# A change to a kernel

A Trainium2 kernel in raw Bass. Each change is traced through the code before it is run; then its result is given, and at the end why.

## The inputs

From the reference program:

~~~python
D_MODEL = 1024
BATCH = 1
SEQ = 256
DEPTH = 1
CTX_LEN = 256
GRID_W = 64
FOURIER_W = 512
FOURIER_GROUPS = 8
RWKV_W = D_MODEL - FOURIER_W
HEAD = 64
N_HEADS = RWKV_W // HEAD
N_DIR = 2
DECAY_RANK = 64
ICLR_RANK = 64
GATE_RANK = 128
D_FF = 2816
RWKV_PROJ_W = 3 * RWKV_W + N_DIR * DECAY_RANK + N_DIR * ICLR_RANK + GATE_RANK
PROJ_W = FOURIER_W + RWKV_PROJ_W
NORM_EPS = 1e-6
GN_EPS = 64e-5
KK_EPS = 1e-12
N_META = 16
Q_BLOCK = 128
EPS = 1e-6
A_HEADS = 8
A_HEAD_DIM = 64
A_QK_WIDTH = A_HEADS * 2 * A_HEAD_DIM
A_V_WIDTH = A_HEADS * 2 * A_HEAD_DIM
B_HEADS = 8
B_KV_HEADS = 2
B_GROUP = B_HEADS // B_KV_HEADS
B_HEAD_DIM = 128
B_Q_WIDTH = B_HEADS * B_HEAD_DIM
B_KV_WIDTH = B_KV_HEADS * B_HEAD_DIM
ROPE_THETA = 10000.0
SPLITS = (A_QK_WIDTH, A_QK_WIDTH, A_V_WIDTH, B_Q_WIDTH, B_KV_WIDTH, B_KV_WIDTH, D_MODEL, D_MODEL)
IN_WIDTH = sum(SPLITS)
N_EXPERTS = 16
EXPERT_FF = 512
CAPACITY_FACTOR = 2
_drawn_inputs = setup_inputs
def setup_inputs(seed=0):
    out = dict(first_inputs(seed))
    for name, value in second_inputs(seed + 1).items():
        if name != "x":
            out[name + "_2"] = value
    return out
def setup_inputs(seed=0):
    import zlib
    import numpy as np
    out = dict(_drawn_inputs(seed))
    spreads = {}
    factors = {'c_ctx': 2.788,
     'decay_w2': 8.0,
     'iclr_a2': 4.795,
     'k_k': 5.703,
     'k_a': 3.854,
     'gn_g': 5.808,
     'gn_b': 6.207,
     'fourier_g': 3.351,
     'ffn_conv_b': 4.426,
     'g_mix_2': 2.984,
     'lambda_q1_2': 8.0,
     'lambda_k1_2': 2.685,
     'g_subln_2': 4.588,
     'g_qnorm_2': 8.0,
     'g_knorm_2': 8.0,
     'g_ffn_2': 3.752}
    for name, (base, spread) in spreads.items():
        noise = np.random.default_rng([zlib.crc32(name.encode()), seed]).standard_normal(out[name].shape)
        drawn = base * np.exp(spread * noise) if base else spread * noise
        out[name] = jnp.asarray(drawn.astype(out[name].dtype))
    for name, factor in factors.items():
        out[name] = (out[name] * factor).astype(out[name].dtype)
    return out
~~~

## The kernel

This version passes the check below. Parts that the changes do not touch are left out, as marked.

~~~python
from contextlib import ExitStack
import math
import numpy as np
import concourse.bass as bass
from concourse import mybir
ALU = mybir.AluOpType
ACT = mybir.ActivationFunctionType
AX = mybir.AxisListType.X
F32 = mybir.dt.float32
P = 128
D = 1024
KD = D // P
TX = 256
TC = 256
TB = TX + TC
FW = 512
RW = 512
HEAD = 64
NJ = RW // P
C = 64
DFF = 2816
NG = DFF // P
GRID = 64
ROWS = TX // GRID
EPS = 1e-6
GN_EPS = 64e-5
KK_EPS = 1e-12
LOG_DECAY = math.exp(-0.5)
META = 16
L = META + TX
QC = ((0, 128), (128, 128), (256, 16))
TAIL, TAIL_HEADS = 32, 4
AH = 8
BH = 8
QK_NORM = 12
V_TURN = 25
NE = 16
EFF = 512
CAP = 2 * L // NE
SLOTS = 64
LAM_INIT = 0.8 - 0.6
IN1_ORDER = (4, 2, 3, 1, 0)
IN2_ORDER = (6, 7, 8, 4, 5, 0, 1, 2, 3, 9, 10, 11, 12)
W_OUT, W_UP, W_DOWN, W_IN2, W_B, W_A, W_OUT2, W_END = 9, 11, 22, 28, 41, 43, 45, 47
ADA_BLOCKS = (0, 1, 3, 4)
FIRST_IN, W_IN = 2, 5
N_ADA = len(ADA_BLOCKS)
FIRST_CHUNKS = 3
RAW_IN = 3
BUSY_BEFORE_TOP, BUSY_BESIDE_TOP = 1, 5
BLOCK_PIECES = 8
LATE_PAIRS = 12
LATE_BUFFER = (3, 4, 0, 1, 2, 3, 4, 0, 1, 2, 0, 1)
LATE_BEFORE = {6: (0, 5), 7: (5, 12)}
COND_TURNED = 1
RAW_UP = 2
PIECE = 256
RING = 4
ESLOTS = 9
WBLK = 4096
def block_columns(b):
    return 384 if b == FIRST_IN else 512
def block_rows(b):
    return 6 if b in (W_DOWN + 2, W_DOWN + 5) else 8
def constant_tables():
    t = {}
    i = np.arange(P)
    t["ident"] = np.eye(P)
    t["ones"] = np.ones((P, P))
    t["pick"] = (i[:, None] % 32 == np.arange(2)[None, :]).astype(float)
    t["headones"] = (i[:, None] // 64 == i[None, :] // 64).astype(float)
    t["eye"] = (i[:, None] % 64 == np.arange(64)[None, :]).astype(float)
    row, col = i[:, None] % 64, np.arange(64)[None, :]
    same_8 = row // 8 == col // 8
    strict = [row < col, row > col]
    t["near"] = np.concatenate([-1.0 * (m & same_8) for m in strict], axis=1)
    t["far"] = np.concatenate([-1.0 * (m & ~same_8) for m in strict], axis=1)
    t["gram"] = np.concatenate([np.concatenate([m, m | (row == col)], axis=1) for m in strict], axis=1).astype(float)
    for d in range(2):
        tok = np.arange(TB) % C
        t[f"keep{d}"] = np.tile((tok != (0 if d == 0 else C - 1)).astype(float), (P, 1))
    head = np.zeros((P, 30))
    head[:64, 14] = head[64:, 15] = 1.0
    t["head_rows"] = head
    g = FW // 8
    cc = np.arange(g)
    ang = 2 * np.pi * np.outer(cc, cc) / g
    for name, f in (("chan_cos", np.cos), ("chan_sin", np.sin)):
        m = np.zeros((P, P))
        m[:64, :64] = m[64:, 64:] = f(ang)
        t[name] = m
    tt = np.arange(TX)
# ... lines 93 to 165 left out
    def wait(self, engine, until=None):
# ... lines 167 to 189 left out
def two_blocks(nc, dram, out):
    with ExitStack() as ctx:
# ... lines 192 to 203 left out
        ring = [whole.take(WBLK) for _ in range(RING)]
        consts = whole.take(NCONST)
        whole.at = max(whole.at, RING * WBLK + CONST["headones"][0] + 3 * D + EFF)
# ... lines 207 to 264 left out
        ms = Places(mem, ring_at, ring_at + RING * WBLK)
# ... lines 266 to 268 left out
        FIRST, SECOND, THIRD = slice(0, C), slice(C, 2 * C), slice(2 * C, 3 * C)
# ... lines 270 to 274 left out
        B1, B2, B3, B4, Q, A2I = (ms.take(*pair) for _ in range(6))
        AO = A2I
# ... lines 277 to 282 left out
        at_gap = Places(mem, RING * WBLK + NCONST, RING * WBLK + CONST["headones"][0] + 3 * D + EFF)
# ... lines 284 to 344 left out
        at_tables = Places(mem, RING * WBLK + CONST["headones"][0], RING * WBLK + CONST["headones"][0] + 3 * D + EFF)
# ... lines 346 to 358 left out
        at_consts = Places(mem, RING * WBLK + CONST["headones"][0],
                           RING * WBLK + CONST["headones"][0] + 3 * D + EFF)
# ... lines 361 to 369 left out
        own_slots = [me.take(WBLK) for _ in range(ESLOTS - RING)]
        eslots = own_slots[0:3] + [ring[3], own_slots[3], ring[0], ring[1], own_slots[4], ring[2]]
        hid = me.take(EFF)
        sqq8 = Places(mem, RING * WBLK + CONST["headones"][0], total).take(KD, L)
# ... lines 374 to 376 left out
        row_sums = at_end.take(2, 2)
        row_bias = at_end.take(2)
        row_root = at_end.take(2)
        row_scale = at_end.take(2)
        sg = Places(mem, arena - KD * TB, arena)
        selA = sg.take(2, NE, SLOTS)
        router = sg.take(KD, NE)
        hgate = sg.take(EFF)
        logit = sg.take(3, NE)
        aff = sg.take(3, NE)
        rstat = sg.take(8)
        top8 = sg.take(8)
        last8 = sg.take(8)
        RN, SUMS = NE, 64
        router_pad = sg.take(KD, RN)
        exp_probe = sg.take(1)
        token_root = sg.take(3)
        token_scale = sg.take(3)
        raw = rt2
        at_selA = Places(mem, arena - KD * TB, arena - KD * TB + 2 * NE * SLOTS)
        xsT = [sg.take(KD, 4, CAP), at_selA.take(KD, 4, CAP)]
        last_use = {}
        for n, b in enumerate(ADA_BLOCKS):
            last_use[b] = ("mod_rows", n + 1)
        last_use[FIRST_IN] = ("proj", FIRST_CHUNKS)
        dense = {"proj": (W_IN, W_OUT), "wout": (W_OUT, W_UP), "up": (W_UP, W_DOWN), "proj2": (W_IN2, W_B),
                 "branch_b": (W_B, W_A), "branch_a": (W_A, W_OUT2), "wout2": (W_OUT2, W_END)}
        for name, (b0, b1) in dense.items():
            n = FIRST_CHUNKS if name == "proj" else 0
            for b in range(b0, b1):
                n += block_columns(b) // P
                last_use[b] = (name, n)
        for n in range(6):
            last_use[W_DOWN + n] = ("down_read", n + 1)
        use = {b: S("ring%d" % (b % RING)) for b in range(RING)}
        def load_block(sp, b, free=True):
            if b >= RING and free:
                sp.wait_ge(S(last_use[b - RING][0]), last_use[b - RING][1])
# ... lines 415 to 422 stand in the diff
            return sum(BLOCK_PIECES if n in (W_OUT, W_OUT + 1) else 1 for n in range(b % RING, b + 1, RING))
        def have_block(engine, b):
            engine.wait_ge(use[b % RING], 16 * pieces_until(b))
        def block_view(b):
            n = block_rows(b) * block_columns(b)
            return ring[b % RING][:, 0:n].rearrange("p (k c) -> p k c", k=block_rows(b))
        def by_pair(b, width):
            return bank(b)[:, 0:NJ * width].rearrange("p (j c) -> p j c", j=NJ)
        block = ctx.enter_context(nc.Block())
        NORMS = {"norm1": (0, 0), "four": (1, 8), "norm2": (2, 12), "gmix": (3, 20), "final1": (4, 20),
                 "gffn": (5, 37)}
        META_SQUARES, FINAL_SQUARES = 21, 21
        HEAD_NORMS = {"qk": 0, "oa": 10}
        ROUTED = {"sums": 1, "logits": 2, "rows_turned": 4, "aff_turned": 5, "late_rows_turned": 7, "places_turned": 8}
        def routed(name, i=0):
            return S("routed_by_tensor"), ROUTED[name] + i
        PREPARED = {"squares_added": 0, "early_mod": KD - 1, "early_coefs": KD}
        def prepared(name, n):
            return S("prepared"), PREPARED[name] + n
        MIX = {"bonus": 0, "far_gate": 4, "centred": 6, "var": 10, "near_gate": 11, "factor": 13}
        def mix_sums(name, n):
            return S("mix_sums"), MIX[name] + n
        SCALAR_SINGLES = ("four_mean", "var_root", "lam_exp", "sums_kept", "logits_exp")
        def scalar_single(name):
            return S("scalar_singles"), SCALAR_SINGLES.index(name) + 1
        BY_VECTOR = {"logits_kept": 1, "aff": 2, "places": 3, "sel": 4, "selA": 6}
        VECTOR_SINGLES = ("cond_cleared", "ka_rest", "mean_mixed")
        def vector_single(name):
            return S("vector_singles"), VECTOR_SINGLES.index(name) + 1
        def by_vector(name, i=0):
            return S("routed_by_vector"), BY_VECTOR[name] + i
        def norm_root(name):
            return S("norm_roots"), NORMS[name][0] + 1
        STEPS = TB // C
        READ_FROM = 4
        JOBS = {"prep_made": (("removalsT", "removals", "A2", "A2T", "A4", "Q1", "W8", "M", "MT", "M2", "M2T", "turned",
# ... lines 459 to 471 stand in the diff
                "chain_kept_by_scalar": (("X1_kept", "X3_kept", "for_state0", "for_state1", "state0"),) * 2,
                "chain_kept_by_vector": (("X2_kept", "for_values0", "for_values1", "state1"),) * 2}
        def turns_of(name):
            return S([k for k, jobs in JOBS.items() if name in jobs[1]][0])
        def jobs_of(jobs, s):
            return [name for name in jobs[s >= READ_FROM] if s < STEPS - 1 or name != "keys_kept"]
        def turn(name, s):
            jobs = [jobs for jobs in JOBS.values() if name in jobs[1]][0]
            earlier = sum(len(jobs_of(jobs, n)) for n in range(s))
            return turns_of(name), earlier + jobs_of(jobs, s).index(name) + 1
        def columns(s):
            return FIRST if s < READ_FROM else BOTH if s < STEPS - 1 else SECOND
        def width_of(s):
            return columns(s).stop - columns(s).start
        def columns_after(s):
            return slice(columns(s).start + C, columns(s).stop + C)
        def spread_bank(s, d):
            return CHAIN if d == 0 or s < STEPS - 1 else 2
        STEPS = TB // C
        EARLY_KEYS = 3 * NJ
        def keys_staged(s, d):
            return S("keys_staged"), EARLY_KEYS + 6 * s + 3 * (d + 1)
        def each_direction(name, s, d):
            return S(name), 2 * s + d + 1
        def each_reading(name, s):
            return S(name), s - READ_FROM + 1
        def chunk_at(s, d):
            return 64 * (s if d == 0 else 3 - s if s < 4 else 11 - s)
        ROWS_BY_SCALAR = {"squares": 1, "last_squares": 3, "root": 4, "scaled": 7}
        ROWS_BY_VECTOR = {"bias": 1, "scale": 3, "out": 4, "last_scale": 5, "last_out": 6}
        def rows_by_scalar(name, i=0):
            return S("rows_by_scalar"), ROWS_BY_SCALAR[name] + i
        def rows_by_vector(name):
            return S("rows_by_vector"), ROWS_BY_VECTOR[name]
        def row_bank(t, half):
            return 4 + 2 * t + half
        def attended_bank(hd):
# ... lines 509 to 533 left out
        def prep_bank(s, i):
            return (4 if s == 0 else 0) + 2 * i
        CHAIN = 4
        SIDE = 6
        def over_banks(b, width):
            return ps[:, b:b + 2, 0:NJ * width].rearrange("p d (j c) -> p d j c", j=NJ)
        @block.sync
        def _(sp):
# ... lines 542 to 545 left out
            def load_late(n):
                use = LATE_BUFFER[n]
                if n >= 2:
                    sp.wait_ge(S("late_ada%d" % (n % 2)), 16 * (n // 2))
                if use in LATE_BUFFER[:n]:
                    sp.wait_ge(S("late_made"), 2 * (max(m for m in range(n) if LATE_BUFFER[m] == use) + 1))
                else:
                    sp.wait_ge(S("mod_rows"), N_ADA)
                sp.dma_start(late_ada[use].rearrange("p n k -> p (n k)"), dram["late_ada"][n])\
                    .then_inc(S("late_ada%d" % (n % 2)), 16)
            for b in range(W_OUT):
                if b == W_IN:
                    sp.dma_start(decay_w, dram["decay_w2"]).then_inc(S("tables_in"), 16)
                if b in LATE_BEFORE:
                    for n in range(*LATE_BEFORE[b]):
                        load_late(n)
                if b == W_OUT - 1:
                    sp.wait_ge(S("late_made"), 2 * LATE_PAIRS)
                load_block(sp, b)
                if b == W_IN:
                    sp.dma_start(iclr_w, dram["iclr_a2"]).then_inc(S("lora_in"), 16)
                    sp.dma_start(consts[:, first:], dram["consts"][:, first:]).then_inc(S("lora_in"), 16)
                    sp.dma_start(gate_w, dram["gate_g2"]).then_inc(S("lora_in"), 16)
            sp.wait_ge(S("kk_recip"), NJ)
            def place_values(s):
                if s == 0:
                    sp.wait_ge(S("proj"), 19)
                    sp.wait_ge(S("values_kept"), 4)
                elif s == 1:
                    sp.wait_ge(S("keys_staged"), EARLY_KEYS)
                else:
                    sp.wait_ge(*turn("state_made", s - 2))
                    if s - 2 >= READ_FROM:
                        sp.wait_ge(*each_reading("y_made", s - 2))
                for d in range(2):
                    for hp, rows in ((0, LOW), (1, HIGH)):
                        sp.dma_start(VS[s % 2][VALUES[d], d, hp, :, :], VT[chunk_at(s, d) // C][rows, :, :])\
                            .then_inc(S("values_placed%d" % (s % 2)), 16)
            for s in range(STEPS):
                place_values(s)
            def load_expert(n, half):
                part = slice(half * WBLK // 2, (half + 1) * WBLK // 2)
                sp.dma_start(eslots[n % ESLOTS][:, part], dram["experts"][n, :, part]).then_inc(S("expert%d_%d" % (n % ESLOTS, half)), 16)
            for b in range(W_OUT, W_END):
# ... lines 590 to 601 stand in the diff
                if b >= W_OUT + 2:
                    load_block(sp, b, free=b >= W_OUT + RING)
                if b == W_UP + 2:
                    sp.wait_ge(S("wout"), KD)
                    for n in range(4):
                        sp.dma_start(last_ada[:, 2 * n:2 * n + 2, :].rearrange("p n k -> p (n k)"),
                                     dram["late_ada"][LATE_PAIRS + n]).then_inc(S("late_ada0"), 16)
                if b == W_OUT2 - 1:
                    sp.wait_ge(S("attended"), 16)
                    load_expert(0, 0)
                    load_expert(0, 1)
                    load_expert(1, 0)
                    load_expert(1, 1)
            FIRST_FREE = {2: ("head_sums", HEAD_NORMS["oa"] + AH), 3: last_use[W_OUT2 - 2],
                          4: ("branch_a_steps", 2 * KD), 5: last_use[W_OUT2 - 1], 6: last_use[W_OUT2],
                          7: ("wout2", KD), 8: last_use[W_OUT2 + 1]}
            for n in range(2, 6 * (NE // 2), 2):
                both = ((n, 0), (n, 1), (n + 1, 0), (n + 1, 1)) if n % 6 < 4 else ((n, 0), (n + 1, 0), (n, 1), (n + 1, 1))
                for m, half in both:
                    if m in FIRST_FREE:
                        sp.wait_ge(S(FIRST_FREE[m][0]), FIRST_FREE[m][1])
                    else:
                        before = m - ESLOTS
                        sp.wait_ge(S(("gate", "up_e", "down_e")[before % 6 // 2]), 2 * (before // 6) + half + 1)
                    load_expert(m, half)
            for t in range(2):
                sp.wait_ge(*rows_by_vector(("out", "last_out")[t]))
                if t == 1:
                    sp.wait_ge(*rows_by_scalar("scaled"))
                sp.dma_start(out[t], rows_out[:, t, :]).then_inc(S("out_written"), 16)
            sp.wait_ge(S("out_written"), 2 * 16)
        @block.tensor
        def _(pe):
            mm = nc.tensor.matmul
            def norm_sums(name, sq, chunks, n, b):
                for c in range(chunks):
                    norm_sum(name, sq, c, chunks, n, b)
# ... lines 639 to 758 left out
            def token_spectrum(j, t):
                if t == 0:
                    pe.wait_ge(S("spectrum_kept"), 4)
                    if j == 0:
                        waits(0, "reads_kept", "gram_kept")
                    if j >= 1:
                        waits(j - 1, "state0", "state1")
                for part, table in ((0, "tok_cos%d"), (1, "tok_sin%d")):
                    last = mm(bank(SIDE)[:, 0:TX], spectrum[:, t, j, part * P:(part + 1) * P], cst(table % t),
                              start=t == 0 and part == 0, stop=t == 1 and part == 1)
                if t == 1:
                    last.then_inc(S("mixed"), 1)
            def waits(s, *names):
                for name in names:
                    pe.wait_ge(*turn(name, s))
            def heads(b, width, lhs, rhs, crossed=True):
                out = over_banks(b, width)
                for j in range(NJ):
                    for hp in (LOW, HIGH):
                        mm(out[hp, 0, j], lhs[hp, 0, j], rhs[hp, 0, j], start=True, stop=True)
                    for hp, to in ((LOW, HIGH), (HIGH, LOW)) if crossed else ((LOW, LOW), (HIGH, HIGH)):
                        last = mm(out[to, 1, j], lhs[hp, 1, j], rhs[hp, 1, j], start=True, stop=True)
                return last
            def product(name, b, lhs, rhs, width=C, crossed=True):
                heads(b, width, lhs, rhs, crossed).then_inc(turns_of(name), 1)
            def removals(s):
                keys, reads = KX[s % 2][:, :, :, FIRST], RX[s % 2]
                for d in range(2):
                    pe.wait_ge(*keys_staged(s, d))
                    pe.wait_ge(*each_direction("reads_staged", s, d))
                if s == 0:
                    pe.wait_ge(S("values_kept"), 4)
                elif s == 1:
                    pe.wait_ge(S("spectrum_kept"), 4)
                else:
                    waits(s - 1, "M4T_kept")
                if s < READ_FROM:
                    product("removalsT", prep_bank(s, 0), keys, reads[:, :, :, BOTH], 2 * C)
                else:
                    product("removalsT", prep_bank(s, 0), keys, reads[:, :, :, FIRST])
            def other_removals(s):
                keys, reads = KX[s % 2][:, :, :, FIRST], RX[s % 2]
                if s >= 2:
                    waits(s - 1, "gram_kept", "reads_kept")
# ... lines 803 to 810 stand in the diff
                waits(s, "A2_kept", "A2T_kept")
                product("A4", prep_bank(s, 0), B4, B3)
            def part_of_near(s):
                waits(s, "A4_kept", "Q0_kept")
                product("Q1", prep_bank(s, 0), B4, Q)
            def turned_keys(s):
                if s >= READ_FROM:
                    pe.wait_ge(*each_reading("own_reads_staged", s))
                    product("keys_turned", prep_bank(s, 1), KX[s % 2][:, :, :, FIRST],
                            RX[s % 2][:, :, :, columns_after(s)], width_of(s))
            def inverse_of_near(s):
                waits(s, "Q1_kept", "A2_raised")
                product("W8", prep_bank(s, 0), A2I, B3)
            def far_part(s):
                waits(s, "W8_kept", "far_kept")
                if s < STEPS - 1:
                    waits(s, "keys_kept")
                if s < READ_FROM:
                    product("M", prep_bank(s, 0), W8, WR[:, :, :, BOTH], 2 * C)
                else:
                    product("M", prep_bank(s, 0), W8, WR[:, :, :, FIRST])
                    waits(s, "GU_kept")
                product("MT", prep_bank(s, 1), WR[:, :, :, FIRST], W8)
            def squares_of_far(s):
                waits(s, "M_kept", "MT_kept")
                if s < READ_FROM:
                    waits(s, "X0_kept")
                product("M2", prep_bank(s, 0), B1, B2)
                product("M2T", prep_bank(s, 1), B2, B1)
            def turned(s):
                if s >= READ_FROM:
                    waits(s, "M2_kept")
                    product("X0", prep_bank(s, 0), W8, WR[:, :, :, columns_after(s)], width_of(s))
                waits(s, "M2T_kept")
                product("turned", prep_bank(s, 1), RX[s % 2][:, :, :, FIRST], KX[s % 2][:, :, :, C:3 * C], 2 * C)
            def fourths_of_far(s):
                waits(s, "M2_kept", "M2T_kept")
                if s >= READ_FROM:
                    waits(s, "X0_kept")
                product("M4T", prep_bank(s, 0), B3, B4)
            def solve(s, name, lhs, rhs, crossed=True):
                product(name, CHAIN, lhs, rhs[:, :, :, columns(s)], width_of(s), crossed)
            def first_factor(s):
                waits(s, "X0_kept", "M4T_kept")
                if s - 1 >= READ_FROM:
                    pe.wait_ge(S("y_kept"), 2 * (s - READ_FROM))
                solve(s, "X1", M4TI, X0)
            def second_factor(s):
                waits(s, "X1_kept", "M2T_raised")
                solve(s, "X2", M2TI, XB)
            def third_factor(s):
                waits(s, "X2_kept", "MT_raised")
                solve(s, "X3", MTI, X0, crossed=False)
            def spread_solution(s, d):
                if d == 0:
                    waits(s, "X3_kept", "reads_kept", "gram_kept")
                elif s < STEPS - 1:
                    waits(s, "for_state0", "for_values0")
# ... lines 869 to 880 left out
                last.then_inc(turns_of("spread%d" % d), 1)
            def state(s):
                waits(s, "for_state0", "for_state1", "for_values0", "for_values1")
                if s == 0:
                    pe.wait_ge(S("state_cleared"), 2)
                else:
                    waits(s - 1, "state0", "state1")
# ... lines 888 to 892 left out
                for r in range(2):
                    for j in range(NJ):
                        for d in range(2):
                            at = (r * NJ + j) * C
                            last = mm(bank(SIDE)[STATE[d], at:at + C], KF[:, d, r, j, FIRST], VS[s % 2][:, d, r, j, :],
                                      start=True, stop=True)
                last.then_inc(turns_of("state_made"), 1)
            def read_out(s):
                waits(s, "for_state1", "for_values1")
                waits(s - 1, "state0", "state1")
# ... lines 903 to 942 left out
            for i in range(1, STEPS + 1):
# ... lines 944 to 972 left out
                elif i == NJ + 1:
                    waits(i - 2, "state0", "state1")
# ... lines 975 to 982 left out
                if i - 1 >= READ_FROM:
# ... lines 984 to 1019 left out
            have_block(pe, W_OUT)
            for j in range(2):
                for kc in range(NJ):
                    mm(bank(j)[:, 0:TX], block_view(W_OUT)[:, kc, j * P:(j + 1) * P], four[:, kc, :],
# ... lines 1024 to 1337 left out
        def bc(ap, *shape):
            return ap.to_broadcast(list(shape))
        def per_channel(cols, n, width):
            return bc(cols.rearrange("p (n o) -> p n o", o=1), P, n, width)
# ... lines 1342 to 1344 left out
        def _(act):
            A = nc.scalar.activation
            act.dma_start(params, dram["params"]).then_inc(S("params_in"), 16)
            def norm(name, src, sq, chunks, n, b, rt, eps, wait=None, width=D):
                for c in range(chunks):
                    if wait:
                        wait(c)
                    A(sq[:, c, 0:n], src[:, c, 0:n], ACT.Square).then_inc(S("norm_squares"), 1)
                if name == "norm1":
                    act.wait_ge(S("mod_turned"), COND_TURNED)
                    for b0 in range(2):
                        A(cond_rows[:, b0 * 512:(b0 + 1) * 512], bank(b0), ACT.Copy).then_inc(S("cond_act"), 1)
                act.wait_ge(S("norm_sums"), NORMS[name][0] + 1)
                A(rt[:, 0:n], bank(b)[:, 0:n], ACT.Sqrt, scale=1.0 / width, bias=eps).then_inc(S("norm_roots"), 1)
            act.wait_ge(S("cond_in"), 16)
            act.wait_ge(*vector_single("cond_cleared"))
            A(cond_act[:, :, 0:2], cond, ACT.Silu).then_inc(S("cond_act"), 1)
            act.wait_ge(S("tokens_in"), 16)
            norm("norm1", tokens, squares, KD, TB, 7, root, EPS)
            for n in range(N_ADA):
                act.wait_ge(S("mod_rows"), n + 1)
                if n >= 2:
                    act.wait_ge(S("mod_turned"), COND_TURNED + n - 1)
                A(mod_rows[:, n % 2, :], bank(4 + n % 2), ACT.Copy).then_inc(S("mod_rows_kept"), 1)
                for c in (2 * n, 2 * n + 1):
                    for half in range(2):
                        act.wait_ge(S("h_scaled"), 2 * c + half + 1)
                        x = h[:, c, half * TC:(half + 1) * TC]
                        A(x, x, ACT.Identity, bias=mod[:, c, 1 - half:2 - half]).then_inc(S("h_ready"), 1)
            def decays(s, d):
                t = chunk_at(s, d)
                if s >= 1:
                    act.wait_ge(*keys_staged(s - 1, d))
                    act.wait_ge(*each_direction("reads_staged", s - 1, d))
                if s - 1 >= READ_FROM:
                    act.wait_ge(*each_reading("own_reads_staged", s - 1))
                A(EC[d], cum[:, d, :, t:t + C], ACT.Exp, scale=-LOG_DECAY)
                A(EI[:, d], cum[:, d, :, t:t + C], ACT.Exp, scale=LOG_DECAY).then_inc(S("decays"), 1)
            def keep(s, name, dst, src, scale=1.0):
                A(dst, src, ACT.Copy, scale=scale).then_inc(turns_of(name), 1)
# ... lines 1385 to 1391 stand in the diff
                act.wait_ge(*turn("A2", s))
                keep(s, "A2_kept", B3, over_banks(prep_bank(s, 0), C))
            def keep_part_of_near(s):
                act.wait_ge(*turn("Q1", s))
                act.wait_ge(*turn("A2_raised", s))
                keep(s, "Q1_kept", B3, over_banks(prep_bank(s, 0), C))
                if READ_FROM <= s < STEPS - 1:
                    act.wait_ge(*turn("keys_turned", s))
                    keep(s, "keys_kept", WR[:, :, :, SECOND], over_banks(prep_bank(s, 1), 2 * C)[:, :, :, FIRST])
            def keep_inverse(s):
                act.wait_ge(*turn("W8", s))
                keep(s, "W8_kept", W8, over_banks(prep_bank(s, 0), C))
            def keep_far(s):
                act.wait_ge(*turn("M", s))
                made = over_banks(prep_bank(s, 0), 2 * C if s < READ_FROM else C)
                keep(s, "M_kept", B2, made[:, :, :, FIRST])
                if s < READ_FROM:
                    keep(s, "X0_kept", X0[:, :, :, FIRST], made[:, :, :, SECOND])
            def keep_turned(s):
                if s >= READ_FROM:
                    act.wait_ge(*turn("X0", s))
                    keep(s, "X0_kept", X0[:, :, :, columns(s)], over_banks(prep_bank(s, 0), width_of(s)))
                act.wait_ge(*turn("turned", s))
                made = over_banks(prep_bank(s, 1), 2 * C)
                A(GR[:, :, 1, :], made[:, 0, :, SECOND], ACT.Copy)
                A(GR[LOW, :, 2, :], made[HIGH, 1, :, FIRST], ACT.Copy)
                keep(s, "reads_kept", GR[HIGH, :, 2, :], made[LOW, 1, :, FIRST])
            def keep_far_square(s):
                act.wait_ge(*turn("M2", s))
                keep(s, "M2_kept", B3, over_banks(prep_bank(s, 0), C))
            def keep_factor(s, name, scale=1.0):
                act.wait_ge(*turn(name, s))
                keep(s, name + "_kept", XB[:, :, :, columns(s)], over_banks(CHAIN, width_of(s)), scale)
            def keep_spread(s, d):
                act.wait_ge(*turn("spread%d" % d, s))
                made = over_banks(spread_bank(s, d), width_of(s))
                keep(s, "for_state%d" % d, KF[STATE[d], d, :, :, columns(s)], made[STATE[d]])
            def keep_state(s):
                act.wait_ge(*turn("state_made", s))
                keep(s, "state0", VS[(s + 1) % 2][HIGH, 0].rearrange("p r j c -> p (r j c)"), bank(SIDE)[HIGH, :])
            def keep_read(s):
                act.wait_ge(S("y_made"), s - READ_FROM + 1)
# ... lines 1434 to 1528 left out
            for i in range(1, STEPS + 1):
# ... lines 1530 to 1564 left out
                if READ_FROM <= i - 1 < STEPS - 2:
# ... lines 1566 to 1761 left out
        def _(dve):
# ... lines 1763 to 1784 left out
            early_b = bc(prm("ada_b", 0, 16).rearrange("p (a c o) -> p a c o", a=2, o=1), P, 2, KD, 2)
            norm1_g = per_channel(prm("norm1_g", 0, KD), KD, 2)
            for n in range(N_ADA):
# ... lines 1788 to 1792 left out
                made = stt(out=coef1[:, two, :], in0=early[:, 1, two, :], scalar=1.0, in1=norm1_g[:, two, :], op0=ALU.add,
                           op1=ALU.mult)
                made.then_inc(S("prepared"), 1)
# ... lines 1796 to 1817 left out
                ts(kk[:, j, :], k[:, j, :], prm("k_k", j), None, ALU.mult).then_inc(S("kk_scaled"), 1)
            def unit_key(j):
                dve.wait_ge(S("kk_root"), j + 1)
                if j >= 1:
                    dve.wait_ge(S("kk_unit"), j)
                V_.reciprocal(rstd, kk_root[j]).then_inc(S("kk_recip"), 1)
                dve.wait_ge(S("kk_recip"), j + 1)
                tt(kk[:, j, :], kk[:, j, :], rstd, ALU.mult).then_inc(S("kk_unit"), 1)
            def decay_sums(d):
                dve.wait_ge(S("lora_taken"), 7 + d)
                dve.wait_ge(S("lora_in"), 48)
                for j in range(NJ):
                    x, keep = cum[:, d, j, :], cst("keep%d" % d)
                    if d == 1:
                        x, keep = x[:, ::-1], keep[:, ::-1]
                    last = V_.tensor_tensor_scan(x, keep, x, 0.0, ALU.mult, ALU.add)
                last.then_inc(S("sums"), 1)
            def masked(dst, src, mask):
                return tt(dst, src, bc(mask, P, 2, NJ, mask.shape[3]), ALU.mult)
            near = cst("near").rearrange("p (d o c) -> p d o c", d=2, o=1)
            grams = cst("gram").rearrange("p (d o c) -> p d o c", d=2, o=1)
            eye = bc(cst("eye").rearrange("p (d j c) -> p d j c", d=1, j=1), P, 2, NJ, C)
            def stage_reads(s):
                for d in range(2):
                    t = chunk_at(s, d)
                    if s >= 2:
                        dve.wait_ge(*turn("spread%d" % d, s - 2))
                    dve.wait_ge(*each_direction("decays", s, d))
                    tt(RX[s % 2][:, d, :, FIRST], kk[:, :, t:t + C], EP[d], ALU.mult).then_inc(S("reads_staged"), 1)
            def stage_own_reads(s):
                for d in range(2):
                    t = chunk_at(s, d)
                    last = tt(RX[s % 2][:, d, :, THIRD], r[:, :, t - TC:t - TC + C], EC[d], ALU.mult)
                last.then_inc(S("own_reads_staged"), 1)
            def keep(s, name, dst):
                dve.wait_ge(*turn(name, s))
                V_.tensor_copy(dst, over_banks(prep_bank(s, 1), C)).then_inc(turns_of(name + "_kept"), 1)
            def keep_raised(s, name, i, dst):
# ... lines 1856 to 1863 stand in the diff
                masked(B1, over_banks(prep_bank(s, 1), C), near[:, ::-1]).then_inc(turns_of("A_kept"), 1)
            def keep_keys(s):
                dve.wait_ge(*(turn("keys_kept", s) if s < STEPS - 1 else turn("keys_turned", s)))
                masked(WR[:, :, :, THIRD], over_banks(prep_bank(s, 1), width_of(s))[:, :, :, width_of(s) - C:],
                       grams[:, :, :, SECOND]).then_inc(turns_of("GU_kept"), 1)
            def keep_grams(s):
                dve.wait_ge(*turn("reads_kept", s))
                made = over_banks(prep_bank(s, 1), 2 * C)
                tt(GR[:, :, 0, :], made[:, 0, :, FIRST], bc(grams[:, 1, :, FIRST], P, NJ, C), ALU.mult)
                for rows, to in ((LOW, HIGH), (HIGH, LOW)):
                    last = tt(GR[to, :, 3, :], made[rows, 1, :, SECOND], bc(grams[rows, 0, :, FIRST], 64, NJ, C), ALU.mult)
                last.then_inc(turns_of("gram_kept"), 1)
            def keep_factor(s):
                dve.wait_ge(*turn("X2", s))
                V_.tensor_copy(X0[:, :, :, columns(s)], over_banks(CHAIN, width_of(s))).then_inc(turns_of("X2_kept"), 1)
            def keep_spread(s, d):
                dve.wait_ge(*turn("spread%d" % d, s))
                rows = VALUES[d]
                made = over_banks(spread_bank(s, d), width_of(s))
                if s < STEPS - 1:
                    last = V_.tensor_copy(KF[rows, d, :, :, FIRST], made[rows, :, :, FIRST])
                if s >= READ_FROM:
                    last = tt(KF[rows, d, :, :, SECOND], made[rows, :, :, width_of(s) - C:],
                              bc(grams[rows, d:d + 1, :, SECOND], 64, 2, NJ, C), ALU.mult)
                last.then_inc(turns_of("for_values%d" % d), 1)
            def add_read(s):
                dve.wait_ge(S("y_made"), s - READ_FROM + 1)
                dve.wait_ge(S("y_kept"), 4)
                for d in range(2):
                    t = chunk_at(s, d) - TC
                    tt(y[:, 0, :, t:t + C],
                       bank(CHAIN)[:, d * NJ * C:(d + 1) * NJ * C].rearrange("p (j c) -> p j c", j=NJ),
                       y[:, 1 - d, :, t:t + C], ALU.add).then_inc(S("y_kept"), 1)
            def keep_state(s):
                dve.wait_ge(*turn("state_made", s))
                V_.tensor_copy(VS[(s + 1) % 2][LOW, 1].rearrange("p r j c -> p (r j c)"), bank(SIDE)[LOW, :])\
                    .then_inc(turns_of("state1"), 1)
# ... lines 1901 to 1942 left out
            for i in range(STEPS):
# ... lines 1944 to 1948 left out
                if i >= 1:
                    dve.wait_ge(*turn("M2T_raised", i - 1))
                keep(i, "A2T", B4)
# ... lines 1952 to 1954 left out
                if i >= READ_FROM:
# ... lines 1956 to 1958 left out
                dve.wait_ge(*turn("Q0_kept", i))
                keep(i, "MT", B1)
# ... lines 1961 to 1965 left out
                keep(i, "M2T", B4)
# ... lines 1967 to 1971 left out
                if READ_FROM <= i + 1 < STEPS:
# ... lines 1973 to 2144 left out
            def maxima_and_weights(i):
                un, old = (units[i] if i < len(units) else None), (units[i - 2] if i >= 2 else None)
                if un:
# ... lines 2148 to 2150 left out
                    if un.diff:
                        slope = (cst2("slopes")[:, un.head // TAIL_HEADS:un.head // TAIL_HEADS + 1] if un.tail
                                 else -2.0 ** (-8.0 * (un.head + 1) / AH) * HEAD ** 0.5)
                        dist = bc(cst2("dist%d" % un.tile)[:, :].rearrange("p (o t) -> p o t", o=1), P, 2, L)
# ... lines 2155 to 2217 left out
            for rows, t0, t1 in parts:
                tt(logit[0:rows, t0:t1, :], made_logits(rows, t0, t1),
                   bc(rstat[0:rows, t0:t1].rearrange("p (t o) -> p t o", o=1), rows, t1 - t0, NE), ALU.subtract)\
# ... lines 2221 to 2232 left out
            for rows, t0, t1 in parts:
                last = tt(aff[0:rows, t0:t1, :], aff[0:rows, t0:t1, :],
                          bc(rstat[0:rows, 3 + t0:3 + t1].rearrange("p (t o) -> p t o", o=1), rows, t1 - t0, NE),
# ... lines 2236 to 2264 left out
            for e0, e1 in ((0, 4), (4, NE)):
                tt(sel[:, :, e0:e1, :], bc(place[:, :, e0:e1, :], P, 2, e1 - e0, CAP), bc(slot, P, 2, e1 - e0, CAP),
# ... lines 2267 to 2269 left out
            tt(selA[:, :, :, 0:CAP], sel, bc(aff[:, 0:2, :].rearrange("p t (e o) -> p t e o", o=1), P, 2, NE, CAP),
# ... lines 2271 to 2299 left out
        def _(pool):
# ... lines 2301 to 2315 left out
            eye = bc(cst("eye").rearrange("p (d j c) -> p d j c", d=1, j=1), P, 2, NJ, C)
            far = bc(cst("far").rearrange("p (d o c) -> p d o c", d=2, o=1), P, 2, NJ, C)
            def put_eyes(b):
                for d in range(2):
                    G.tensor_copy(KX[b][:, d, :, (THIRD, SECOND)[d]], bc(one_eye, P, NJ, C))
            def stage_keys(s):
                for d in range(2):
                    t = chunk_at(s, d)
                    if s >= 2:
                        pool.wait_ge(*turn("spread%d" % d, s - 2))
                    keys, last_token = KX[s % 2][:, d], C - 1 if d == 0 else 0
                    pool.wait_ge(*each_direction("decays", s, d))
                    n(tt(keys[:, :, FIRST], iclr[:, d, :, t:t + C], EI[:, d], ALU.mult))
                    n(tt(keys[:, :, (SECOND, THIRD)[d]], kd[d][:, :, t:t + C], EI[:, d], ALU.mult))
                    n(tt(RX[s % 2][:, d, :, SECOND], bc(one_eye, P, NJ, C),
                         bc(EC[d][:, :, last_token:last_token + 1], P, NJ, C), ALU.mult))
            def raise_one(s, name, dst, src, ready):
                pool.wait_ge(*turn(ready, s))
                tt(dst, src, eye, ALU.add).then_inc(turns_of(name), 1)
# ... lines 2335 to 2338 left out
            for i in range(STEPS):
                raise_one(i, "Q0_kept", Q, B1, "A_kept")
                pool.wait_ge(*turn("removalsT_copied", i))
                tt(WR[:, :, :, FIRST], AO, far, ALU.mult).then_inc(turns_of("far_kept"), 1)
                pool.wait_ge(*turn("far_kept", i))
                raise_one(i, "A2_raised", A2I, B3, "A2_kept")
# ... lines 2345 to 2349 left out
                raise_one(i, "MT_raised", MTI, B1, "MT_kept")
                if i == 0:
                    stage_keys(1)
                raise_one(i, "M2T_raised", M2TI, B4, "M2T_kept")
# ... lines 2354 to 2395 left out
def laid_out(i):
# ... lines 2397 to 2408 left out
    opening.update(zip([FIRST_IN] + list(range(W_IN, W_OUT)), [blocks_of(i["w_in"][0], 8, 512)[n] for n in IN1_ORDER]))
    blocks = ([opening[b] for b in range(W_OUT)] + blocks_of(i["w_out"][0], 8, 512)
# ... lines 2411 to 2450 left out
~~~

## The check

Each version is built for the chip and then run in the instruction-level simulator with its race detector on. The run must end, and the outputs must be finite and agree with the reference within bounds. A version can fail by a data race, a semaphore race, a deadlock, NaN or inf, wrong values, a read of memory that it has not written, or a refusal by the build. The simulator fills memory that was never written with NaN and refuses most reads of bytes that still belong to an earlier tile.

## Change 1, to the kernel above

~~~diff
--- before.py
+++ after.py
@@ -415,8 +415,8 @@
             n = block_rows(b) * block_columns(b)
             sp.dma_start(ring[b % RING][:, 0:n], dram["weights"][b, :, 0:n]).then_inc(use[b % RING], 16)
         def load_piece(sp, b, i):
-            if i >= 1:
-                sp.wait_ge(use[b % RING], 16 * (pieces_until(b - RING) + i))
+            if i >= 2:
+                sp.wait_ge(use[b % RING], 16 * (pieces_until(b - RING) + i - 1))
             part = slice(i * WBLK // BLOCK_PIECES, (i + 1) * WBLK // BLOCK_PIECES)
             sp.dma_start(ring[b % RING][:, part], dram["weights"][b, :, part]).then_inc(use[b % RING], 16)
         def pieces_until(b):
@@ -459,13 +459,13 @@
                                "M4T"),
                               ("removalsT", "removals", "A2", "A2T", "A4", "Q1", "keys_turned", "W8", "M", "MT", "M2",
                                "M2T", "X0", "turned", "M4T")),
-                "prep_kept_by_scalar": (("removalsT_copied", "keys_kept", "A2_kept", "Q1_kept", "W8_kept", "M_kept",
+                "prep_kept_by_scalar": (("backward_copied", "removalsT_copied", "keys_kept", "A2_kept", "Q1_kept", "W8_kept", "M_kept",
                                          "X0_kept", "M2_kept", "reads_kept"),
-                                        ("removalsT_copied", "A2_kept", "Q1_kept", "keys_kept", "W8_kept", "M_kept",
+                                        ("backward_copied", "removalsT_copied", "A2_kept", "Q1_kept", "keys_kept", "W8_kept", "M_kept",
                                          "M2_kept", "X0_kept", "reads_kept")),
-                "prep_kept_by_vector": (("AT_kept", "A_kept", "A2T_kept", "A4_kept", "MT_kept", "M2T_kept", "M4T_kept",
+                "prep_kept_by_vector": (("forward_kept", "AT_kept", "A_kept", "A2T_kept", "A4_kept", "MT_kept", "M2T_kept", "M4T_kept",
                                          "gram_kept"),
-                                        ("AT_kept", "A_kept", "A2T_kept", "A4_kept", "GU_kept", "MT_kept", "M2T_kept",
+                                        ("forward_kept", "AT_kept", "A_kept", "A2T_kept", "A4_kept", "GU_kept", "MT_kept", "M2T_kept",
                                          "M4T_kept", "gram_kept")),
                 "prep_kept_by_pool": (("Q0_kept", "far_kept", "A2_raised", "MT_raised", "M2T_raised"),) * 2,
                 "chain_made": (("X1", "X2", "X3", "spread0", "spread1", "state_made"),) * 2,
@@ -590,12 +590,11 @@
                 if b == W_OUT:
                     sp.wait_ge(*turn("M2T", STEPS - 1))
                     sp.wait_ge(*turn("MT_raised", STEPS - 1))
-                    load_piece(sp, W_OUT, 0)
+                    for i in range(BLOCK_PIECES):
+                        load_piece(sp, W_OUT, i)
                     sp.wait_ge(*turn("M4T", STEPS - 1))
                     sp.wait_ge(*turn("M2T_raised", STEPS - 1))
-                    load_piece(sp, W_OUT + 1, 0)
-                    for i in range(1, BLOCK_PIECES):
-                        load_piece(sp, W_OUT, i)
+                    for i in range(BLOCK_PIECES):
                         load_piece(sp, W_OUT + 1, i)
                 elif b == W_OUT + 2:
                     sp.wait_ge(*turn("spread1", STEPS - 1))
@@ -803,8 +802,7 @@
                 product("removals", prep_bank(s, 1), reads[:, :, :, FIRST], keys)
             def squares_of_near(s):
                 waits(s, "A_kept", "AT_kept")
-                if s < READ_FROM:
-                    waits(s, "keys_kept")
+                waits(s, "keys_kept" if s < READ_FROM else "removalsT_copied")
                 product("A2", prep_bank(s, 0), B1, B2)
                 product("A2T", prep_bank(s, 1), B2, B1)
             def fourths_of_near(s):
@@ -1385,7 +1383,9 @@
             def keep_removalsT(s):
                 act.wait_ge(*turn("removalsT", s))
                 made = over_banks(prep_bank(s, 0), 2 * C if s < READ_FROM else C)
-                keep(s, "removalsT_copied", AO, made[:, :, :, FIRST])
+                keep(s, "backward_copied", AO[:, 1], made[:, 1, :, FIRST])
+                act.wait_ge(*turn("forward_kept", s))
+                keep(s, "removalsT_copied", AO[:, 0], made[:, 0, :, FIRST])
                 if s < READ_FROM:
                     keep(s, "keys_kept", WR[:, :, :, SECOND], made[:, :, :, SECOND])
             def keep_square(s):
@@ -1856,8 +1856,11 @@
                 dve.wait_ge(*turn(name, s))
                 tt(dst, over_banks(prep_bank(s, i), C), eye, ALU.add).then_inc(turns_of(name + "_kept"), 1)
             def keep_removals(s):
-                dve.wait_ge(*turn("removalsT_copied", s))
-                masked(B2, AO, near).then_inc(turns_of("AT_kept"), 1)
+                dve.wait_ge(*turn("removalsT", s))
+                made = over_banks(prep_bank(s, 0), 2 * C if s < READ_FROM else C)
+                tt(B2[:, 0], made[:, 0, :, FIRST], bc(near[:, 0], P, NJ, C), ALU.mult).then_inc(turns_of("forward_kept"), 1)
+                dve.wait_ge(*turn("backward_copied", s))
+                tt(B2[:, 1], AO[:, 1], bc(near[:, 1], P, NJ, C), ALU.mult).then_inc(turns_of("AT_kept"), 1)
                 dve.wait_ge(*turn("removals", s))
                 if s >= 1:
                     dve.wait_ge(*turn("MT_raised", s - 1))
~~~

### Trace

1. The diff, in its order.
 - `load_piece`: the throttle moves from `i >= 1`, target base+i, to `i >= 2`, target base+i-1. It touches `use[b % RING]`, ring slots 1 and 2, and blocks 9 and 10.
 - `JOBS`: adds "backward_copied" to the scalar list and "forward_kept" to the vector list.
 - SP at `W_OUT`: all eight pieces of block 9 are issued before the waits on "M4T" and "M2T_raised", then all eight pieces of block 10.
 - `squares_of_near`: adds a wait on "removalsT_copied" for s >= 4.
 - `keep_removalsT`: one copy becomes two, by direction, into `AO[:, 1]` and then `AO[:, 0]`.
 - `keep_removals`: the vector engine reads PSUM direction 0 directly, then `AO[:, 1]`. It writes the two halves of B2.

2. Job counts. `turn` counts positions in the list. The scalar engine issues backward_copied and then removalsT_copied, followed in `keep_removalsT` by keys_kept for s < 4. For later s, the printed A2, Q1 and keys order matches the second list. The vector engine issues forward_kept, then AT_kept, then the masked A_kept. Each new name has one increment per s in both tuples. At s = 0, backward_copied is 1 and removalsT_copied is 2, and forward_kept is 1 and AT_kept is 2. The counts agree.

3. PSUM banks of the split. `over_banks` takes `ps[:, b:b + 2, ...]`, so the direction index is the bank. With width 128, 4 × 128 = 512 fp32 fills one 2 KiB bank. At s = 0 `prep_bank(0, 0)` is 4: scalar reads bank 5 (direction 1) while vector reads bank 4. Could scalar reach bank 4 while vector is still there? `act.wait_ge(*turn("forward_kept", s))` precedes the second copy. At s = 1 the banks are 0 and 1, with the same order; at s = 7 the width is 64, still one bank per direction. The Trainium skill on PSUM says that two engines on different banks run clean, so no conflict arises here.

4. Could the two engines wait in a circle? Vector's first multiply waits only on "removalsT", and scalar's first copy the same. Scalar's second needs forward_kept, and vector's second needs backward_copied, each the other's first instruction. No cycle exists.

5. Shapes of the new operands. `near` is [P, 2, 1, C], so `near[:, 0]` is [P, 1, C], broadcast to [P, 4, 64]. `made[:, 0, :, FIRST]` and `B2[:, 0]` are [P, 4, 64]. There is one PSUM input and one SBUF input, both legal for the vector engine.

6. Does the earlier write of B2 hit an old reader? At s = 1 the removalsT increment is counted after "M4T" of s = 0 in the one list of tensor jobs. M2 and M2T, the readers of B2, precede it, and the skill states that matmuls complete in program order. The scalar write M_kept of s-1 was awaited before M2. At s = 7 the wait on M4T_kept of s = 6 gives the same. AO is overwritten by pool's A2_raised only after far_kept and A2_kept; A2 needs AT_kept, so the vector read of `AO[:, 1]` is finished. B2 and AO are ordered.

7. A2 overwrites `prep_bank(s, 0)`. For s < 4 the tensor engine waits keys_kept, the last read. For s >= 4 AT_kept does not cover scalar's copy of direction 0, but the added removalsT_copied does; vector's read lies before AT_kept. That gap is closed.

8. Semaphore values of `load_piece`. For b = 9 the slot is 1. `pieces_until(5)` covers n = 1, 5, each 1 piece: base 2, value 32. Piece 0 goes out with no wait, piece 1 likewise. At i = 2 the wait is 16 × (2 + 2 - 1) = 48. Two DMAs are then in flight on `use[1]`, able to bring it to 64.

9. Question: is 48 met by piece 0 alone? Each DMA adds 16 as separate engine completions. The skill's DMA page states that two DMAs in flight on one semaphore can fill each other's count, so a threshold for the first can pass from a mixture. Eight increments of piece 0 plus eight of piece 1 reach 48 while neither has landed. Issue order on SP does not help, since the same page says completion is not FIFO per issuing engine.

10. Middle trip, i = 4: four pieces have been issued and the wait is 16 × 5 = 80, so at least two of them may have increments outstanding. Last trip, i = 7: the wait is 16 × 8 = 128, with seven pieces issued and a possible 144. Block 10 in slot 2 has base `pieces_until(6)` = 2 and repeats the pattern. In the old code i = 1 waits for 48 with only piece 0 issued, so each wait was the full sum of everything in flight. Here no wait from i = 2 on is a full sum.

11. Does a later wait repair this? `have_block(pe, W_OUT)` waits for 16 × 10 = 160, the full total, so the weights read are complete. The throttle waits themselves remain ambiguous. Nothing else orders piece i-1's increments against the wait that targets piece i-2.

12. The moved pieces. Pieces 1 to 7 of block 9 formerly followed "M4T" and "M2T_raised"; now they follow only "M2T" and "MT_raised". They write 512 fp32 each of slot 1, over the region that `ms` carves into. Tenants such as KX, RX or W8 there could still be read by "X0" or "turned" of s = 7. The layout lines 267 to 274 are left out, so which buffers lie in slot 1 cannot be settled. A data race is possible here but not shown.

13. Weighing. The direction split closes: its riskiest access, vector reading direction 0 of PSUM beside the scalar engine, is covered by the forward_kept wait and the added removalsT_copied wait. The moved loads are an open possibility. The throttle fault is certain on every schedule: with two DMAs unfinished on one semaphore, a partial threshold can be met by different increments. The forecast is a semaphore race on `use[1]`, first at the wait for 48.

Verdict before the run: it fails with a semaphore race (chance of passing: 12 in 100).

### Result

The version failed with a semaphore race.

~~~text
SemaphoreRace: SP (I-157) waits for semaphore $101 ring1 >= 48, which can be met by SP (I-154) (incremented it to 48) and also by SP (I-155) (incremented it to 64): on hardware the wait may pass after either.
~~~

## Trying a fix

Steps 8 and 9 found this fault: SP's wait I-157 is the one at `i` = 2 of block 9, `use[1]` is $101 ring1, and I-154 and I-155 are pieces 0 and 1. Each wait must count every piece issued; waiting once per pair keeps two in flight.

~~~diff
--- before.py
+++ after.py
@@ -416,6 +416,6 @@
             sp.dma_start(ring[b % RING][:, 0:n], dram["weights"][b, :, 0:n]).then_inc(use[b % RING], 16)
         def load_piece(sp, b, i):
-            if i >= 2:
-                sp.wait_ge(use[b % RING], 16 * (pieces_until(b - RING) + i - 1))
+            if i >= 2 and i % 2 == 0:
+                sp.wait_ge(use[b % RING], 16 * (pieces_until(b - RING) + i))
             part = slice(i * WBLK // BLOCK_PIECES, (i + 1) * WBLK // BLOCK_PIECES)
             sp.dma_start(ring[b % RING][:, part], dram["weights"][b, :, part]).then_inc(use[b % RING], 16)
~~~

Waits at `i` = 2, 4 and 6 now ask for 64, 96 and 128, the full sum issued on each ring semaphore, so either piece of a pair may finish first. `have_block` still asks for 160, and no new semaphore is spent. The main risk is a data race hidden so far: pieces 1 to 7 of block 9 precede the "M4T" wait, and the layout of slot 1 is left out. The existing waits before piece 0 likely cover that whole slot. Chance of passing: 66 in 100.

The patched version passed the check.

The check confirms the full-sum waits, and the pass shows no data race from the moved loads; no chip ran the patched version. The forecast's cover for slot 1 was a guess at left-out layout lines. The patch cures the ambiguous wait. It gives up an overlap at `i` = 2, 4 and 6: the second piece of a pair must now also finish before the next pair is issued. "Each wait must count every piece issued" is too strong: an uncounted increment ordered after the counted ones, or after the wait, is safe.

## Why change 1 failed

The rule is that, among DMAs sharing a semaphore, an increment which a wait leaves uncounted must be ordered after the wait or after the increments that it counts. The Trainium skill's DMA page gives the mechanism: DMAs sharing a semaphore fill each other's count. Before the change, each wait from `i >= 1` was the full sum of what had been issued.

From the printed lines a chip would likely lose nothing. The wait is only a throttle, the pieces write disjoint `part` slices, and the reader's `have_block(pe, W_OUT)` waits for the full total.

The trace in hindsight. Steps 8 and 9 decided it and hold, and step 10 recounts correctly for the later trips. Step 11 also holds: the full total keeps the weights whole, while the throttle waits stay ambiguous. Step 12 left the moved loads open; the patched version keeps them and passed, so the simulator found no race there. Its range of left-out lines is slightly off, since the markers leave out 266 to 268 and 270 to 274; the line between, with the slices `FIRST`, `SECOND` and `THIRD`, is printed and does not settle the layout. The direction split of steps 3 to 7 also stands in the patched version, which supports those closures in the simulator only.

To carry over. When a change deepens a DMA throttle on one shared semaphore, compare each wait's target with the sum of all increments issued by then: a target below that sum can be met by a mixture unless the uncounted increments are ordered after the counted ones or after the wait. Then look at what relies on the wait, to tell lost data from a checker's objection.
